# A change to a kernel

A Trainium2 kernel in raw Bass. Each change is traced through the code before it is run; then its result is given, and at the end why.

## The inputs

From the reference program:

~~~python
D_MODEL = 1024
BATCH = 1
SEQ = 256
DEPTH = 2
HEAD_DIM = 64
QBLOCK = 128
ROPE_THETA = 10000.0
PLE_DIM = 256
LN_EPS = 1e-5
RMS_EPS = 1e-6
NEG = -1e30
BIG = 1e30
A_HEADS = 8
IDX_HEADS = 8
IDX_DIM = 64
DSA_TOPK_MAX = 256
B_HEADS = 8
CMP_LEN = 32
CMP_STRIDE = 16
SEL_LEN = 32
SEL_BLOCKS_MAX = 8
WINDOW = 512
C_HEADS = 16
FORGET_BIAS_INIT = 3.0
N_EXPERTS = 64
TOP_K = 8
N_GROUPS = 8
TOPK_GROUPS = 4
D_EXPERT = 256
ROUTED_SCALE = 2.5
EXPERT_BLOCK = 256
N_EVEN = (DEPTH + 1) // 2
N_ODD = DEPTH // 2
ALPHA = (2.0 * DEPTH) ** 0.25
BETA = (8.0 * DEPTH) ** -0.25
MIX_A = A_HEADS * HEAD_DIM
MIX_B = B_HEADS * HEAD_DIM
MIX_EVEN = MIX_A + MIX_B
MIX_ODD = C_HEADS * HEAD_DIM
EVEN_SPLITS = (MIX_A, HEAD_DIM, HEAD_DIM, IDX_HEADS * IDX_DIM, IDX_DIM, IDX_HEADS, MIX_B, 6 * HEAD_DIM, 3 * B_HEADS)
EVEN_COLS = sum(EVEN_SPLITS)
ODD_SPLITS = (MIX_ODD, MIX_ODD, MIX_ODD, C_HEADS)
ODD_COLS = sum(ODD_SPLITS)
kernel_name = 'hybrid_dsa_nsa_fox_moe_trunk'
~~~

The reference program's inputs, by name, type and shape:

~~~text
x: float32 [1, 256, 1024]
p: float32 [2, 1, 256, 256]
ev_w_in: float32 [1, 1024, 2144]
ev_b_gate: float32 [1, 24]
ev_cmp_pos_k: float32 [1, 32, 64]
ev_cmp_w1_k: float32 [1, 2048, 64]
ev_cmp_w2_k: float32 [1, 64, 64]
ev_cmp_pos_v: float32 [1, 32, 64]
ev_cmp_w1_v: float32 [1, 2048, 64]
ev_cmp_w2_v: float32 [1, 64, 64]
ev_w_o: float32 [1, 1024, 1024]
od_w_in: float32 [1, 1024, 3088]
od_b_f: float32 [1, 16]
od_w_o: float32 [1, 1024, 1024]
ln1_g: float32 [2, 1024]
ln1_b: float32 [2, 1024]
ln2_g: float32 [2, 1024]
ln2_b: float32 [2, 1024]
router_w: float32 [2, 1024, 64]
router_bias: float32 [2, 64]
exp_w1: float32 [2, 64, 1024, 256]
exp_w3: float32 [2, 64, 1024, 256]
exp_w2: float32 [2, 64, 256, 1024]
sh_w1: float32 [2, 1024, 256]
sh_w3: float32 [2, 1024, 256]
sh_w2: float32 [2, 256, 1024]
ple_w_gate: float32 [2, 1024, 1024]
ple_w_proj: float32 [2, 256, 1024]
ple_norm_g: float32 [2, 1024]
~~~

## The kernel

This version passes the check below. Parts that the changes do not touch are left out, as marked.

~~~python
from contextlib import ExitStack
import numpy as np
import concourse.bass as bass
from concourse import mybir
ALU = mybir.AluOpType
ACT = mybir.ActivationFunctionType
F32 = mybir.dt.float32
F32R = mybir.dt.float32r
BF16 = mybir.dt.bfloat16
AX_X = mybir.AxisListType.X
P = 128
D = 1024
DC = D // P
SEQ = 256
NT = SEQ // P
DEPTH = 2
# ... lines 17 to 49 left out
PIECE = 512
# ... lines 51 to 105 left out
def build_trunk(nc, a, out):
    with ExitStack() as ctx:
# ... lines 108 to 110 left out
        def sem(name):
            if name not in sems:
                sems[name] = ctx.enter_context(nc.semaphore(name))
            return sems[name]
        ps = ctx.enter_context(nc.psum_tensor("ps", [P, 8, 512], F32))
        ring = sb("ring", RING, SLOT)
        const = sb("const", C_END)
        x_tok = sb("x_tok", NT, D)
        xT = sb("xT", DC, SEQ)
# ... lines 120 to 127 left out
        roped = sb("roped", NT, 2048)
# ... lines 129 to 150 left out
        scores = roped[:, :, :].rearrange("p t n -> p (t n)").rearrange("p (u n) -> p u n", u=4)
        cmp_w1 = o_tok[:, :, :].rearrange("p t n -> p (t n)").rearrange("p (l f) -> p l f", l=CMP_LEN)
        h_silu_all = roped[:, 0, 0:512]
        h_all = roped[:, 0, 512:1024]
        y_acc = o_tok
# ... lines 156 to 170 left out
        xe_even = (xT[:, :, :].rearrange("p a n -> p (a n)").rearrange("p (c n) -> p c n", c=DC // 2),
# ... lines 172 to 181 left out
        shared_w2 = ((small[:, 0:PIECE], small[:, PIECE:D]), (selbias_flat, tmp_o))
        extra_w3 = proj_flat[:, NT * D:2 * NT * D].rearrange("p (c f) -> p c f", c=DC)
        extra_w1 = x_tok[:, :, :].rearrange("p t n -> p (t n)").rearrange("p (c f) -> p c f", c=DC)
        roped_flat = roped[:, :, :].rearrange("p t n -> p (t n)")
        extra_w2 = ((roped_flat[:, 2944:2944 + PIECE], roped_flat[:, 2944 + PIECE:2944 + D]),
                    (h_silu_all, router_w[:, :, :].rearrange("p c n -> p (c n)")))
        h_silu = roped[:, 0, 1536:1792]
        h_exp = roped[:, 0, 1792:2048]
# ... lines 190 to 192 left out
        chosen = roped[:, 1, 0:128].rearrange("p (t n) -> p t n", t=NT)
        place = roped[:, 1, 128:256].rearrange("p (t n) -> p t n", t=NT)
        gates_over = roped[:, 1, 256:384].rearrange("p (t n) -> p t n", t=NT)
# ... lines 196 to 203 left out
        rstd = rows[:, 42:43]
# ... lines 205 to 216 left out
        var_eps = rows[:, 488:489]
        newton = rows[:, 489:490]
# ... lines 219 to 230 left out
        proj_pieces = {
            0: [(512, 1024), (1024, 1536), (1536, 2048), (2048, EVEN_COLS), (0, 512)],
            1: [(3 * D, ODD_COLS)] + [(c, c + PIECE) for c in range(0, 3 * D, PIECE)],
# ... lines 234 to 236 left out
        for L in range(DEPTH):
# ... lines 238 to 240 left out
            for n, (c0, c1) in enumerate(proj_pieces[L % 2]):
                static_item([piece(w_in, c0, c1)], ("proj_mm", L, n))
            for n in range(2):
                static_item([piece_by_head(w_o, n * PIECE, (n + 1) * PIECE)], ("wo_mm", L, n))
# ... lines 245 to 247 left out
            static_item([((0, 2 * D), (2, D), a["ple_w_proj"][L].rearrange("(p c) n -> p c n", c=2))], ("ple_mm", L, 0))
            for n in range(2):
                static_item([piece_by_head(a["ple_w_gate"][L], n * PIECE, (n + 1) * PIECE)], ("ple_mm", L, 1 + n))
        def release_value(rel):
# ... lines 252 to 258 left out
            return sem(f"ple_mm{L}"), NT * 2 + n if n else NT
        loaded, w1_loaded_at, down_loaded_at = [], [], []
        total, w1_total, down_total = [0] * RING, [0] * RING, [0] * RING
        for k, (parts, (_, _, e)) in enumerate(items):
# ... lines 263 to 278 left out
        UP_N = DC * FE
# ... lines 280 to 288 left out
        LAST_BANK = (2, 6)
# ... lines 290 to 293 left out
        def rope_views(t, src, n, dst):
            to = o_tok if src == QA else roped
            if src == KS:
                return (proj[:, t, KS:KS + 4 * HD].rearrange("p (n q h k) -> p n q h k", n=2, q=2, h=2)[:, :, 0],
                        roped[:, t, dst * HD:(dst + 4) * HD].rearrange("p (n q h k) -> p n q h k", n=2, q=2, h=2)[:, :, 0],
# ... lines 299 to 302 left out
        def rope(eng, step, src, dst, cs, sn, tmp, rows_=P):
# ... lines 304 to 311 left out
            return eng.tensor_tensor(dst[:, :, 1, :], dst[:, :, 1, :], tmp, ALU.add)
# ... lines 313 to 319 left out
        FIRST_SCORES = (2, 2)
        def out_bank(what, g):
            return (6 if g < 2 else 7) if what == "fox" else (6 if what == "dsa" else 7)
        BRANCH = {"sel": (20, 28, VS), "win": (20, 30, VW), "dsa": (0, 8, VA)}
        def n_keys(t):
# ... lines 325 to 330 stand in the diff
            def up_load(slot, w1, w3):
                gate_load(slot, w1)
                lin_load(slot, w3)
            def gate_load(slot, w1):
                sp.dma_start(ring[:, slot, 0:UP_N], w1.rearrange(rows_of, c=DC)).then_inc(w1_loaded[slot], 16)
# ... lines 336 to 342 left out
            def shared_load(L):
# ... lines 344 to 350 left out
                for half in range(2):
                    sp.dma_start(shared_w2[1][half], rows_f[:, 1, half * PIECE:(half + 1) * PIECE]).then_inc(sem("shared_w2_loaded"), 16)
# ... lines 353 to 359 left out
            def extra_down_load(L, e):
                rows_f = a["exp_w2"][L, e].rearrange("(p f) n -> p f n", f=2)
                for f in range(2):
                    if f:
                        sp.wait_ge(sem("shared_h"), NT * (L + 1))
                    for half in range(2):
                        sp.dma_start(extra_w2[f][half], rows_f[:, f, half * PIECE:(half + 1) * PIECE]).then_inc(sem("extra_loaded"), 16)
# ... lines 367 to 372 left out
            sp.dma_start(x_tok[:, 0, :], a["x"][0, 0:P, :]).then_inc(sem("x_loaded0"), 16)
            sp.dma_start(ident, a["const"][:, C_ID:C_ID + P]).then_inc(sem("ident_loaded"), 16)
            for L in range(DEPTH):
# ... lines 376 to 378 left out
                while k < end:
                    if k == e0 + UNROLL:
                        def two_slots(s, c0, c1):
                            return ring[:, s:s + 2, c0:c1] if s + 1 < RING else ring[:, s::1 - RING, c0:c1]
                        def pair_load(i, u, halves=False):
                            s = (e0 + u) % RING
                            e = i * UNROLL + u
                            two = slice(e, e + 2) if isinstance(i, int) else bass.ds(e, 2)
# ... lines 387 to 413 left out
                            elif halves:
# ... lines 415 to 417 left out
                                for half in range(2):
                                    cols = slice(half * UP_N // 2, (half + 1) * UP_N // 2)
                                    sp.dma_start(two_slots(s, UP_N + cols.start, UP_N + cols.stop),
                                                 a["exp_w3"][L, two].rearrange("e (p c) f -> p e (c f)", c=DC)[:, :, cols])\
# ... lines 422 to 442 left out
                            for half in range(2):
                                cols = slice(half * PIECE, (half + 1) * PIECE)
                                for b in range(2):
                                    w2 = ring[:, (s + b) % RING, DOWN0:DOWN0 + 2 * D].rearrange("p (c f) -> p c f", c=2)
                                    sp.dma_start(w2[:, :, cols], a["exp_w2"][L, e + b].rearrange("(p c) f -> p c f", c=2)[:, :, cols])\
# ... lines 448 to 470 left out
                    if k == e0 + NE + 1:
                        sp.wait_ge(sem("exp_up"), L * PAIRS + PAIRS - 4)
                        sp.wait_ge(sem("gb_used"), NT * (3 * L + 1))
                        for n, row in enumerate(("ln2_g", "ln2_b")):
# ... lines 475 to 481 left out
                    elif k == 0:
# ... lines 483 to 485 left out
                        sp.dma_start(x_tok[:, 1, :], a["x"][0, P:SEQ, :]).then_inc(sem("x_loaded1"), 16)
                        sp.dma_start(slot_view(k, n, c)[:, DC // 2:DC, :], src[:, DC // 2:DC, :]).then_inc(w_loaded[0], 16)
                    else:
                        for (lo, hi), (c, n), src in parts:
                            sp.dma_start(slot_view(k, n, c), src).then_inc(w_loaded[k % RING], 16)
                    if k == 0:
                        sp.dma_start(const[:, P:C_END], a["const"][:, P:C_END]).then_inc(sem("const_loaded"), 16)
# ... lines 493 to 502 stand in the diff
            pool.wait_ge(w_loaded[1], loaded[1])
            pool.dma_start(bgate[:, :], a["ev_b_gate"][0].partition_broadcast(P)).then_inc(sem("bias_loaded"), 16)
            pool.dma_start(fox_b[:, :], a["od_b_f"][0].partition_broadcast(P)).then_inc(sem("bias_loaded"), 16)
            pe_t = qkT[:, 16, 0:2 * HD]
            pool.dma_start(pe_t[0:CMP_LEN, 0:HD], a["ev_cmp_pos_k"][0]).then_inc(sem("cmp_loaded"), 16)
# ... lines 508 to 537 left out
            for n, (src, heads, dst) in enumerate(((KA, 1, 8), (QB, 8, 20), (KS, 2, 28), (QA, 8, 0))):
# ... lines 539 to 545 left out
                ins.then_inc(sem("roped"), 1)
                pool.wait_ge(sem("roped"), n + 1)
            def rope_late_queries(part):
# ... lines 549 to 552 left out
                if part == 0:
                    pool.wait_ge(sem("proj_t1_0"), 5)
                    step(pool.tensor_tensor(tmp, q[:, :, 1, :], sn8, ALU.mult))
                elif part == 1:
                    step(pool.tensor_tensor(d, q, c.to_broadcast([P, 8, 2, 32]), ALU.mult))
                elif part == 2:
                    step(pool.tensor_tensor(d[:, :, 0, :], d[:, :, 0, :], tmp, ALU.subtract))
                else:
                    step(pool.tensor_tensor(tmp, q[:, :, 0, :], sn8, ALU.mult))
                    pool.tensor_tensor(d[:, :, 1, :], d[:, :, 1, :], tmp, ALU.add).then_inc(sem("roped"), 1)
                    pool.wait_ge(sem("roped"), 5)
            for L in range(DEPTH):
                if L:
                    load_layer(L)
                for v, (what, t, g) in enumerate(UNITS[L % 2]):
                    K = n_keys(t)
                    pool.wait_ge(sem("sc_coef"), FIRST_UNIT[L] + v + 1)
                    part = scores[:, v % 4, 0:4 * K].rearrange("p (s k) -> p s k", s=4)
                    pool.tensor_tensor(part, part, coef[:, v % 4, :].unsqueeze(2).to_broadcast([P, 4, K]), ALU.mult)\
# ... lines 572 to 574 left out
                for t in range(NT):
                    pool.wait_ge(sem("x_high"), NT * L + t + 1)
                    pool.tensor_tensor(x_lo[:, t, :].rearrange("p (c n) -> p n c", c=DC),
                                       x_tok[:, t, :].rearrange("p (n c) -> p n c", c=DC),
# ... lines 579 to 584 left out
        def _(pe):
# ... lines 586 to 592 left out
            def transpose_normed(L, t, halves=(0, 1)):
                for half in halves:
                    pe.wait_ge(sem("ln2_out"), 2 * NT * L + 2 * t + half + 1)
                    for c in range(4 * half, 4 * half + 4):
                        ins = pe.transpose(ps[:, LAST_BANK[t] + half, (c % 4) * P:(c % 4 + 1) * P],
                                           x_tok[:, t, c * P:(c + 1) * P], ident)
                    if t == 0 and half == 0:
                        ins.then_inc(sem("xT_tp_half"), 1)
                ins.then_inc(sem("xT_tp"), 1)
            def wait_chunk(j, t, c):
                if c == 0 and t == 0:
                    pe.wait_ge(sem("xT_half"), j + 1)
                elif c == (DC // 2 if t == 0 else 0):
                    wait_tile("xT", j, t)
# ... lines 607 to 610 left out
            def unit_scores(L, u):
                what, t, g = UNITS[L % 2][u]
                K = n_keys(t)
                if u >= 2:
                    pe.wait_ge(sem("sc_exp"), FIRST_UNIT[L] + u - 1)
                for j in range(2):
                    heads = [(unit_slots(g)[2 * half + j], slice(HD * half, HD * half + HD),
                              ps[:, 2 * (u % 2) + half, j * K:(j + 1) * K]) for half in range(2)]
                    for h, r, o in heads:
                        q0, k0, _ = BRANCH.get(what, (0, 2 * 8 + 2 * (h // 2), None))
                        ins = pe.matmul(o, qkT[r, (q0 + h) // 2 if what != "fox" else h // 2, t * P:(t + 1) * P],
                                        qkT[r, k0 // 2, 0:K], start=j == 0, stop=False, skip_group_check=True)
                    if what == "fox":
                        for h, r, o in heads:
                            ins = pe.matmul(o, aug_q[r, h // 2, t * P:(t + 1) * P], aug_k[r, 0:K],
                                            start=False, stop=False, skip_group_check=True)
# ... lines 627 to 630 left out
                for half in range(2):
# ... lines 632 to 636 left out
                    ins = pe.matmul(o[:, :, K - n:K], ident_bf, mask.unsqueeze(1).to_broadcast([P, 2, n]),
                                    start=False, stop=True, skip_group_check=True)
                ins.then_inc(sem("sc_mm"), 1)
            def attention(L):
# ... lines 641 to 643 left out
                for u in range(U + 4):
                    if L == 0 and u == 5:
                        pe.wait_ge(sem("roped"), 4)
# ... lines 647 to 656 left out
                    if L == 0 and u == 9:
                        pe.wait_ge(sem("roped"), 5)
# ... lines 659 to 678 left out
                    if L == 0 and u in CMP_STEP:
                        tt = CMP_STEP.index(u)
                        pe.wait_ge(sem("cmp_pT_copied"), 1)
                        for j in range(4):
                            pe.matmul(ps[:, 7, j * P:(j + 1) * P], v_bd[:, j * P:(j + 1) * P], small_pT[:, tt, :],
                                      start=False, stop=False, skip_group_check=True)
                    if u >= 4:
# ... lines 686 to 694 left out
                        opened.add((bank, t))
                        c0 = (2 * g % 4) * P
                        for c in range(t + 1):
                            if what == "fox":
                                for j in range(2):
                                    for half in range(2):
                                        h = unit_slots(g)[2 * half + j]
                                        ins = pe.matmul(ps[half * HD:(half + 1) * HD, bank, c0 + j * P:c0 + (j + 1) * P],
                                                        v_fox[:, c, h * HD:(h + 1) * HD], probs[:, 2 * half + j, c, :],
                                                        start=first and c == 0 and j == 0, stop=c == t, skip_group_check=True)
                            else:
                                for half in range(2):
                                    ins = pe.matmul(ps[half * HD:(half + 1) * HD, bank, c0:c0 + 2 * P],
                                                    proj[:, c, BRANCH[what][2]:BRANCH[what][2] + HD],
                                                    probs[:, 2 * half:2 * half + 2, c, :],
                                                    start=first and c == 0, stop=c == t, skip_group_check=True)
# ... lines 711 to 727 left out
            def router(L, t):
                wait_tile("xT", 3 * L + 1, t)
# ... lines 730 to 762 left out
            for L in range(DEPTH):
                if L % 2 == 0:
# ... lines 765 to 767 left out
                    def project_first():
# ... lines 769 to 781 left out
                        wait_tile("xT", 3 * L, 0)
# ... lines 783 to 788 left out
                        wait_tile("xT", 3 * L, 1)
# ... lines 790 to 870 left out
                    pe.wait_ge(sem("roped"), 3)
# ... lines 872 to 876 left out
                else:
                    kf, kq = first_item[L], first_item[L] + 1
                    for t in range(NT):
# ... lines 880 to 889 left out
                        for b in range(4):
                            if b == 2 and t == 0:
                                pe.wait_ge(sem(f"ple_out{L - 1}"), 4)
# ... lines 893 to 988 left out
                def gather(o, j, bank=0, halves=(0, 1)):
                    if j == 0:
                        pe.wait_ge(sem("sel_built"), o + (O0 + 1))
                    for c in halves:
                        by_tile = ps[:, bank + c, :].rearrange("p (e t s) -> p e t s", e=8, t=NT)
                        for t in range(NT):
                            for part in (x_hi, x_lo):
                                ins = pe.matmul(by_tile[:, :, t, :], part[:, t, (2 * j + c) * P:(2 * j + c + 1) * P],
                                                sel[:, t, :].rearrange("p (e s) -> p e s", e=8),
                                                start=(part is x_hi), stop=(part is x_lo), skip_group_check=True)
# ... lines 999 to 1062 left out
                def exp_down(m, par, first, by_half=False):
# ... lines 1064 to 1073 left out
                    def down_rows(b, f, half):
                        if m in (RING // 2, AGAIN // 2) and b == 0:
                            return extra_w2[f][half]
                        return views[b][:, f, half * PIECE:(half + 1) * PIECE]
# ... lines 1078 to 1091 left out
                def tile_rows(t):
                    return slice(t * SLOTS, (t + 1) * SLOTS)
                def scatter(m, half, par, bank=6):
# ... lines 1095 to 1102 left out
                    for part in (y_hi, y_lo):
                        for t in range(NT):
                            ins = pe.matmul(ps[:, bank + t, :], selT[tile_rows(t), par, :],
                                            part[tile_rows(t), half * PIECE:(half + 1) * PIECE],
                                            start=(part is y_hi), stop=(part is y_lo))
# ... lines 1108 to 1164 left out
                for half in range(2):
                    cols = slice(half * PIECE, (half + 1) * PIECE)
# ... lines 1167 to 1170 left out
                    for t in range(NT):
                        rows_t = tile_rows(t)
                        if half == 0:
                            for part in (y_hi, y_lo):
                                ins = pe.matmul(ps[:, LAST_BANK[t] + half, :], selT[rows_t, 1, :], part[rows_t, cols],
                                                start=(part is y_hi), stop=(part is y_lo))
                        else:
                            ins = pe.matmul(ps[:, LAST_BANK[t] + half, :], selT[rows_t, 1, :].bitcast(F32),
                                            y_last[rows_t, :], start=True, stop=True)
                        ins.then_inc(sem("scattered_half") if half == 0 else sem("scattered"), 1)
                with pe.If(flag > 0):
# ... lines 1182 to 1184 left out
                    for t in range(NT):
                        for c in range(DC):
                            ins = pe.transpose(ps[:, 2 * t + c // 4, (c % 4) * P:(c % 4 + 1) * P], x_tok[:, t, c::DC], ident)
# ... lines 1188 to 1199 left out
                for t in range(NT):
                    for half in range(2):
                        for c in range(2):
                            ins = pe.matmul(ps[:, PLE_BANK[t] + half, :], ple_pT[:, c, t * P:(t + 1) * P],
                                            w[:, c, half * PIECE:(half + 1) * PIECE], start=(c == 0), stop=(c == 1))
                    ins.then_inc(sem(f"ple_mm{L}"), 1)
                transpose_normed(L, 0)
                for t in range(NT):
                    for n in range(2):
                        if n == 1 and t == 1 and L + 1 < DEPTH:
                            pe.wait_ge(sem(f"ple_out{L}"), 2)
                            transpose_tile(x_tok, 0)
# ... lines 1212 to 1225 stand in the diff
                if t == 0:
                    act.wait_ge(sem("xT_tp_half"), count // NT + 1)
                    act.activation(xT[:, 0:4, 0:P], ps[:, banks[0], :].rearrange("p (c n) -> p c n", c=4),
                                   ACT.Copy).then_inc(sem("xT_half"), 1)
                act.wait_ge(sem("xT_tp"), count + t + 1)
                c0 = 4 if t == 0 else 0
                act.activation(xT[:, c0:c0 + 4, t * P:(t + 1) * P],
                               ps[:, banks[t] + c0 // 4, :].rearrange("p (c n) -> p c n", c=4),
                               ACT.Copy).then_inc(sem(name), 1)
            def attention(L):
                units = UNITS[L % 2]
                U, B = len(units), FIRST_UNIT[L]
                for u in range(U + 4):
                    if L == 0 and u == 0:
                        act.wait_ge(sem("gate_z"), 1)
                        act.activation(gate_sig, gate_sig, ACT.Exp, scale=-1.0).then_inc(sem("gate_e"), 1)
                    if u < U:
                        what, t, g = units[u]
                        K = n_keys(t)
# ... lines 1245 to 1263 left out
                    for n, (bank, t, last, c0) in enumerate(OUTS[L]):
                        if n % 2 == 0 and u == last + 4:
                            act.wait_ge(sem("pv_mm"), B + last + 1)
                            act.activation(xT[:, c0:c0 + 4, t * P:(t + 1) * P],
                                           ps[:, bank, :].rearrange("p (c n) -> p c n", c=4), ACT.Copy).then_inc(sem("oT_act"), 1)
            def copy_queries(t):
                act.wait_ge(sem("qkT_tp"), len(QKT_BATCHES) + t + 1)
                act.activation(qkT[:, 0:4, t * P:(t + 1) * P], ps[:, 5, :].rearrange("p (c n) -> p c n", c=4),
                               ACT.Copy, scale=SCALE).then_inc(sem("qkT_copied"), 1)
            def copy_pairs(m, scale=1.0):
                blocks, bank = QKT_BATCHES[m]
                n = len(blocks)
                act.wait_ge(sem("qkT_tp"), m + 1)
                act.activation(qkT[:, blocks[0]:blocks[0] + n, :],
                               ps[:, bank:bank + 2, :].rearrange("p b (c n) -> p (b c) n", c=2)[:, 0:n, :],
                               ACT.Copy, scale=scale).then_inc(sem("qkT_copied"), 1)
            rs_count = [0]
# ... lines 1281 to 1287 stand in the diff
                    copy_T("xT_act", tp, t)
                tp += NT
                if L % 2 == 0:
                    def copy_tile(j, t):
                        c0, c1 = proj_pieces[0][j]
                        act.wait_ge(sem(f"proj_mm{L}"), 2 * j + t + 1)
# ... lines 1294 to 1306 left out
                    def duplicate(name, need, src):
                        act.wait_ge(sem(name), need)
                        if src == 28:
                            two = roped[:, :, src * HD:(src + 4) * HD].rearrange("p t (n q d) -> p t n q d", n=2, q=2)
                            act.activation(two[:, :, :, 1], two[:, :, :, 0], ACT.Copy).then_inc(sem("dup"), 1)
                            return
                        act.activation(roped[:, :, (src + 1) * HD:(src + 2) * HD], roped[:, :, src * HD:(src + 1) * HD],
# ... lines 1314 to 1324 left out
                    duplicate("roped", 1, 8)
                    index_relu(2)
                    duplicate("roped", 3, 28)
                    act.wait_ge(sem("cmp_h"), 1)
                    act.activation(small[0:HD, 160:160 + N_CMP], ps[0:HD, 4, 0:N_CMP], ACT.Exp, scale=-1.0)
                    act.activation(small[0:HD, 176:176 + N_CMP], ps[0:HD, 5, 0:N_CMP], ACT.Exp, scale=-1.0)\
# ... lines 1331 to 1336 left out
                else:
# ... lines 1338 to 1340 left out
                    act.activation(fox_t, fox_t, ACT.Exp, scale=-1.0).then_inc(sem("fox_e"), 1)
                    act.wait_ge(sem("fox_e"), 1)
                    act.activation(fox_t, fox_t, ACT.Ln, bias=1.0).then_inc(sem("fox_ln"), 1)
                    for j in range(4):
                        act.wait_ge(sem(f"proj_mm{L}"), NT + 2 * j + 1)
                        act.activation(qkT[:, 4 * j:4 * j + 2, :], ps[:, 2 * j % 4, :], ACT.Copy, scale=SCALE if j < 2 else 1.0)\
                           .then_inc(sem(f"proj_t0_{L}"), 1)
                    for j in range(2):
                        act.wait_ge(sem(f"proj_mm{L}"), NT + 8 + 2 * j + 1)
                        act.activation(v_fox[:, 0, j * PIECE:(j + 1) * PIECE], ps[:, 4 + 2 * j, :], ACT.Copy)\
# ... lines 1351 to 1356 left out
                def x_high(t):
                    act.wait_ge(sem("ln1_out"), NT * L + t + 1)
                    act.activation(x_hi[:, t, :].rearrange("p (c n) -> p c n", c=DC),
                                   x_tok[:, t, :].rearrange("p (n c) -> p c n", c=DC), ACT.Copy).then_inc(sem("x_high"), 1)
                def router_exp(t):
                    act.wait_ge(sem("router_mm"), NT * L + t + 1)
                    act.activation(sig[:, t, :], ps[:, 6 + t, 0:NE], ACT.Exp, scale=-1.0).then_inc(sem("router_e"), 1)
                def y_begin(t):
                    act.activation(y_acc[:, t, :], x_tok[:, t, :], ACT.Copy, scale=ALPHA).then_inc(sem("y_begun"), 1)
# ... lines 1366 to 1414 left out
                def y_high_by_half(m):
                    act.wait_ge(sem("scattered"), 2 * m + 2 * M0)
                    act.wait_ge(sem("down_half"), L + 1)
                    act.activation(y_hi[:, 0:PIECE], ps[:, 4, :], ACT.Copy).then_inc(sem("y_high_half"), 1)
# ... lines 1419 to 1438 left out
                for j, bank in enumerate((0, 6, 4, 0)):
# ... lines 1440 to 1454 left out
                with act.If(flag > 0):
                    act.wait_ge(sem(f"over_xT_tp{L}"), 1)
                    for t in range(NT):
                        ins = act.activation(xT[:, :, t * P:(t + 1) * P],
# ... lines 1459 to 1464 left out
                copy_T("xT_act", tp, 0, LAST_BANK)
                for t in range(NT):
                    act.wait_ge(sem(f"ple_mm{L}"), t + 1)
                    act.activation(roped[:, t, 0:D], ps[:, PLE_BANK[t]:PLE_BANK[t] + 2, :], ACT.Square,
                                   accum_out=ple_ss[:, t:t + 1]).then_inc(sem("ple_sq"), 1)
                rsqrt_guess()
                copy_T("xT_act", tp, 1, LAST_BANK)
                tp += NT
                rsqrt_guess()
# ... lines 1474 to 1485 stand in the diff
            rs_count = [0]
            chain = sem("dve_step")
            def seq(ins):
                step[0] += 1
                ins.then_inc(chain, 1)
                dve.wait_ge(chain, step[0])
            def copy_T(name, count, bank=2):
                for t in range(1, NT):
                    dve.wait_ge(sem("xT_tp"), count + t + 1)
                    dve.tensor_copy(xT[:, 4:8, t * P:(t + 1) * P],
                                    ps[:, bank + 1, :].rearrange("p (c n) -> p c n", c=4))\
                       .then_inc(sem(name), 1)
            def topk_round(n):
                t = n // 8
                K = n_keys(t)
                s = selbias[:, t, 0:K]
                causal = const[:, C_CAUSAL + SEQ - K:C_CAUSAL + SEQ]
                if n % 8 == 0:
                    seq(dve.scalar_tensor_tensor(s, s, IDX_SCALE, causal, ALU.mult, ALU.add))
                seq(dve.max(best8, s))
                seq(dve.match_replace(s, best8, s, TAKEN))
                if n % 8 == 7:
                    seq(dve.tensor_scalar(s, s, TAKEN, 1.0, ALU.is_equal, ALU.subtract))
                    dve.scalar_tensor_tensor(selected_bf[t], s, -NEG, causal, ALU.mult, ALU.add).then_inc(sem("selected"), 1)
            def branch_gates():
                dve.wait_ge(sem("gate_e"), 1)
                seq(dve.tensor_scalar(gate_sig, gate_sig, 1.0, None, ALU.add))
                seq(dve.reciprocal(gate_sig, gate_sig))
            def cmp_probs():
                dve.wait_ge(sem("cmp_e"), 1)
                seq(dve.tensor_reduce(cmp_m, cmp_all, AX_X, ALU.add))
# ... lines 1517 to 1523 left out
            def compressed_max():
                dve.wait_ge(sem("cmp_sc"), 1)
                for t in range(NT):
                    ins = dve.scalar_tensor_tensor(
# ... lines 1528 to 1530 left out
                        ALU.mult, ALU.add)
                seq(ins)
                seq(dve.tensor_reduce(cmp_m, cmp_all, AX_X, ALU.max, negate=True))
                dve.tensor_tensor(cmp_all, cmp_all, cmp_m.unsqueeze(2).to_broadcast([P, 16, CMP_PAD]), ALU.add)\
                   .then_inc(sem("cmp_sub"), 1)
            def unit_max(L, u):
                K = n_keys(UNITS[L % 2][u][1])
# ... lines 1538 to 1543 left out
            def attention(L):
                units = UNITS[L % 2]
                U, B = len(units), FIRST_UNIT[L]
                for u in range(U + 4):
# ... lines 1548 to 1577 left out
                    for n, (bank, t, last, c0) in enumerate(OUTS[L]):
                        if n % 2 == 1 and u == last + 4:
                            dve.wait_ge(sem("pv_mm"), B + last + 1)
                            dve.tensor_copy(xT[:, c0:c0 + 4, t * P:(t + 1) * P],
                                            ps[:, bank, :].rearrange("p (c n) -> p c n", c=4)).then_inc(sem("oT_dve"), 1)
            def rsqrt(v, scale, eps):
                variance(v, scale, eps)
# ... lines 1585 to 1597 stand in the diff
                s = sig[:, t, :]
                dve.wait_ge(sem("router_e"), NT * L + t + 1)
                seq(dve.tensor_scalar(s, s, 1.0, None, ALU.add))
                seq(dve.reciprocal(s, s))
                seq(dve.tensor_tensor(sb_, s, router_b[:, :], ALU.add))
# ... lines 1603 to 1605 left out
                seq(dve.tensor_tensor(gscore, gmax[:, :, 0], gmax[:, :, 1], ALU.add))
# ... lines 1607 to 1612 left out
                seq(dve.scalar_tensor_tensor(sb3, gm, -NEG, sb3, ALU.mult, ALU.add))
# ... lines 1614 to 1618 left out
                seq(dve.tensor_reduce(rstd, g1, AX_X, ALU.add))
                seq(dve.reciprocal(rstd, rstd))
                dve.tensor_scalar(g1, g1, rstd, ROUTED_SCALE, ALU.mult, ALU.mult).then_inc(sem("router_dve"), 1)
# ... lines 1622 to 1626 left out
            def normed(L, which, t, src, loaded_rows, need):
# ... lines 1628 to 1630 left out
                seq(dve.scalar_tensor_tensor(x_tok[:, t, :], src[:, t, :], mean_var[:, 0:1], gb_row[:, 0, :], ALU.subtract, ALU.mult))
                rsqrt_end()
                for half in range(1 if which == 1 else 2):
                    cols = slice(0, D) if which == 1 else slice(half * PIECE, (half + 1) * PIECE)
                    seq(dve.scalar_tensor_tensor(x_tok[:, t, cols], x_tok[:, t, cols], rstd, gb_row[:, 1, cols], ALU.mult, ALU.add))
                    dve.engine_nop().then_inc(sem(f"ln{which}_out"), 1)
                dve.engine_nop().then_inc(sem("gb_used"), 1)
            def first_norm(L):
                for t in range(NT):
                    for half in range(2):
                        xs = x_tok[:, t, half * PIECE:(half + 1) * PIECE]
# ... lines 1642 to 1644 left out
                        seq(dve.scalar_tensor_tensor(xs, xs, ALPHA, ps[:, 2 * t + half, :], ALU.mult, ALU.add))
                        seq(dve.bn_stats(stats[:, t, half, :], xs))
                    normed(L, 1, t, x_tok, sem("gb_loaded"), 32 * (2 * L + 1))
            def second_norm(L, t):
                normed(L, 2, t, y_acc, sem("ln2_loaded"), 32 * (L + 1))
# ... lines 1650 to 1652 left out
            for L in range(DEPTH):
# ... lines 1654 to 1658 left out
                if L % 2 == 0:
# ... lines 1660 to 1666 left out
                    def compressed_blocks():
# ... lines 1668 to 1671 left out
                        for half in range(2):
                            rows_l = slice(half * CMP_STRIDE, (half + 1) * CMP_STRIDE)
                            ins = dve.tensor_tensor(cmp_blk[:, rows_l, :], strides[:, :, half:half + N_CMP],
                                                    peT[:, rows_l].unsqueeze(2).to_broadcast([P, CMP_STRIDE, N_CMP]), ALU.add)
                        ins.then_inc(sem("cmp_blk"), 1)
                    def compressed_silu():
                        dve.wait_ge(sem("cmp_exp"), 1)
                        seq(dve.tensor_scalar(small[0:HD, 160:192], small[0:HD, 160:192], 1.0, None, ALU.add))
# ... lines 1680 to 1683 left out
                    for n in range(NT * HEADS):
                        t, h = n // HEADS, n % HEADS
                        K = n_keys(t)
# ... lines 1687 to 1690 left out
                        else:
                            ins = dve.scalar_tensor_tensor(selbias[:, t, 0:K], relu_buf[:, n % 8, 0:K], w,
                                                           selbias[:, t, 0:K], ALU.mult, ALU.add)
# ... lines 1694 to 1720 left out
                    dve.tensor_tensor(gate_sig.rearrange("p (t n) -> p t n", t=NT), proj[:, :, GB:GB + 24],
                                      bgate[:, :].unsqueeze(1).to_broadcast([P, NT, 24]), ALU.add).then_inc(sem("gate_z"), 1)
# ... lines 1723 to 1729 left out
                else:
# ... lines 1731 to 1733 left out
                    dve.tensor_tensor(z.rearrange("p (t n) -> p t n", t=NT), ps[:, 4, 0:NT * FOX_HEADS].rearrange("p (t n) -> p t n", t=NT),
                                          fox_b[:, :].unsqueeze(1).to_broadcast([P, NT, FOX_HEADS]), ALU.add)\
# ... lines 1736 to 1759 left out
                    seq(dve.scalar_tensor_tensor(d2, d2, is_part[1], d1, ALU.mult, ALU.add))
                    seq(dve.scalar_tensor_tensor(d3, d3, is_part[2], d2, ALU.mult, ALU.add))
                    dve.tensor_scalar(aug_k, d3, is_k, is_q, ALU.mult, ALU.add)
                    seq(dve.tensor_scalar(aug_d, d3, is_q, is_k, ALU.mult, ALU.add))
# ... lines 1764 to 1766 left out
                    for j in range(2):
# ... lines 1768 to 1770 left out
                        dve.tensor_copy(v_fox[:, 1, j * PIECE:(j + 1) * PIECE], ps[:, 4 + 2 * j + 1, :])\
# ... lines 1772 to 1786 left out
                def one_hot(dst, o):
                    cols = slice(8 * o, 8 * o + 8) if isinstance(o, int) else bass.ds(8 * o, 8)
                    for t in range(NT):
                        own = (dst[:, t, :].rearrange("p (e s) -> p e s", e=8) if dst is sel else
                               dst[:, :, t, :].rearrange("p u (b s) -> p u b s", b=2))
                        slots = place[:, t, cols]
# ... lines 1793 to 1823 left out
                def add_y(m, half, bank=6):
                    ys = y_acc[:, :, half * PIECE:(half + 1) * PIECE]
# ... lines 1826 to 1830 left out
                    dve.tensor_tensor(ys, ps[:, bank:bank + 2, :], ys, ALU.add).then_inc(sem("y_added"), 1)
# ... lines 1832 to 1835 left out
                def add_shared(q):
                    cols = slice(q % 2 * PIECE, (q % 2 + 1) * PIECE)
                    ys = y_acc[:, q // 2, cols]
                    dve.wait_ge(sem("shared_down"), 4 * L + q + 1)
                    dve.tensor_tensor(ys, ps[:, 1, :], ys, ALU.add).then_inc(sem("shared_added"), 1)
                    dve.wait_ge(sem("shared_added"), 4 * L + q + 1)
                def y_low_by_half(m):
                    dve.wait_ge(sem("y_high_half"), L + 1)
                    dve.tensor_tensor(y_lo[:, 0:PIECE], ps[:, 4, :], y_hi[:, 0:PIECE], ALU.subtract).then_inc(sem("y_split"), 1)
                def add_last(t, half):
                    bank = LAST_BANK[t]
                    ys = y_acc[:, t, half * PIECE:(half + 1) * PIECE]
                    if half == 0:
                        dve.wait_ge(sem("scattered_half"), NT * L + t + 1)
                        seq(dve.tensor_tensor(ys, ps[:, bank + half, :], ys, ALU.add))
                    else:
                        dve.wait_ge(sem("scattered"), 2 * (M0 + PAIRS - 1) + t + 1)
                        dve.tensor_tensor(ys, ps[:, bank + half, :], ys, ALU.add).then_inc(sem("y_added"), 1)
                        dve.wait_ge(sem("y_added"), 2 * (M0 + PAIRS - 1) + t + 1)
                def stats_of(t, half):
                    seq(dve.bn_stats(stats[:, t, half, :], y_acc[:, t, half * PIECE:(half + 1) * PIECE]))
                def dve_step(m, o, u, build=True, build_bf=True, add=True, second=6):
                    if add and second:
# ... lines 1859 to 1863 left out
                    if add and not second:
# ... lines 1865 to 1867 left out
                    if add:
# ... lines 1869 to 1884 left out
                dve_step(0, 0, 0, add=False)
# ... lines 1886 to 1900 left out
                with dve.If(flag > 0):
                    for t in range(NT):
                        dve.tensor_tensor(x_tok[:, t, :].rearrange("p (n c) -> p n c", c=DC),
                                          x_hi[:, t, :].rearrange("p (c n) -> p n c", c=DC).bitcast(F32),
                                          x_lo[:, t, :].rearrange("p (c n) -> p n c", c=DC).bitcast(F32), ALU.add).then_inc(sem(f"over_h{L}"), 1)
                    with dve.Fori(0, NE) as e:
# ... lines 1907 to 1909 left out
                        for t in range(NT):
                            ins = dve.scalar_tensor_tensor(y_acc[:, t, :], ps[:, 2 * t:2 * t + 2, :].rearrange("p b n -> p (b n)"),
                                                           gates_over[:, t, bass.ds(e, 1)], y_acc[:, t, :], ALU.mult, ALU.add)
                        ins.then_inc(sem(f"over_added{L}"), 1)
                    dve.wait_ge(sem(f"over_added{L}"), NE)
                    for half in range(2):
                        dve.bn_stats(stats[:, 0, half, :], y_acc[:, 0, half * PIECE:(half + 1) * PIECE])                           .then_inc(sem(f"over_added{L}"), 1)
# ... lines 1917 to 1922 left out
                copy_T("xT_dve", tp, LAST_BANK[1])
                tp += NT
                for t in range(NT):
                    dve.wait_ge(sem("ple_sq"), NT * L + t + 1)
                    rsqrt(ple_ss[:, t:t + 1], 1.0 / D, RMS_EPS)
                    dve.wait_ge(sem("gb_loaded"), 32 * (2 * L + 2))
                    seq(dve.scalar_tensor_tensor(y_acc[:, t, :], ps[:, PLE_BANK[t]:PLE_BANK[t] + 2, :].rearrange("p b n -> p (b n)"),
                                                 rstd, gb_row[:, 0, :], ALU.mult, ALU.mult))
# ... lines 1931 to 1941 stand in the diff
        'ple_w_proj', 'ple_norm_g']
def kernel(**inputs):
    import numpy as _np
    import concourse.bacc as _bacc
    from concourse import mybir as _mybir
# ... lines 1947 to 1957 left out
~~~

## The check

Each version is built for the chip and then run in the instruction-level simulator with its race detector on. The run must end, and the outputs must be finite and agree with the reference within bounds. A version can fail by a data race, a semaphore race, a deadlock, NaN or inf, wrong values, a read of memory that it has not written, or a refusal by the build. The simulator fills memory that was never written with NaN and refuses most reads of bytes that still belong to an earlier tile.

## Change 1, to the kernel above

~~~diff
--- before.py
+++ after.py
@@ -325,6 +325,13 @@
             return (t + 1) * P
         def unit_slots(g):
             return [4 * g + 2 * j + parity for parity in range(2) for j in range(2)]
+        def out_parts(L, t, half):
+            whole = slice(half * PIECE, (half + 1) * PIECE)
+            if L + 1 < DEPTH or t + 1 < NT or half == 0:
+                return [whole]
+            return [slice(c, c + PIECE // 2) for c in range(whole.start, whole.stop, PIECE // 2)]
+        def part_bank(t, half, part):
+            return LAST_BANK[t] + half if part == 0 else LAST_BANK[0] + 1
         @block.sync
         def _(sp):
             rows_of = "(p c) f -> p (c f)"
@@ -493,10 +500,10 @@
                     k += 1
             for t in range(NT):
                 for half in range(2):
-                    sp.wait_ge(sem(f"ple_out{DEPTH - 1}"), 2 * t + half + 1)
-                    cols = slice(half * PIECE, (half + 1) * PIECE)
-                    sp.dma_start(out[0, t * P:(t + 1) * P, cols], x_tok[:, t, cols]).then_inc(sem("out_stored"), 16)
-            sp.wait_ge(sem("out_stored"), 32 * NT)
+                    for n, cols in enumerate(out_parts(DEPTH - 1, t, half)):
+                        sp.wait_ge(sem(f"ple_out{DEPTH - 1}"), 2 * t + half + n + 1)
+                        sp.dma_start(out[0, t * P:(t + 1) * P, cols], x_tok[:, t, cols]).then_inc(sem("out_stored"), 16)
+            sp.wait_ge(sem("out_stored"), 32 * NT + 16)
         @block.gpsimd
         def _(pool):
             pool.memset(small[:, 0:1024], 0.0).then_inc(sem("small_zero"), 1)
@@ -1212,14 +1219,18 @@
                         if t == 0:
                             wait_item(pe, kp + 1 + n)
                         w = slot_view(kp + 1 + n, PIECE, DC)
-                        for c in range(DC):
-                            if n == 1 and t == 0 and c == DC - 2:
-                                transpose_normed(L, 1)
-                            if n == 0:
-                                wait_chunk(3 * L + 2, t, c)
-                            ins = pe.matmul(ps[:, LAST_BANK[t] + n, :], xT[:, c, t * P:(t + 1) * P], w[:, c, :],
-                                            start=(c == 0), stop=(c == DC - 1))
-                        ins.then_inc(sem(f"ple_mm{L}"), 1)
+                        for i, part in enumerate(out_parts(L, t, n)):
+                            cols = slice(part.start - n * PIECE, part.stop - n * PIECE)
+                            if i:
+                                pe.wait_ge(sem(f"ple_out{L}"), 2)
+                            for c in range(DC):
+                                if n == 1 and t == 0 and c == DC - 2:
+                                    transpose_normed(L, 1)
+                                if n == 0:
+                                    wait_chunk(3 * L + 2, t, c)
+                                ins = pe.matmul(ps[:, part_bank(t, n, i), cols], xT[:, c, t * P:(t + 1) * P], w[:, c, cols],
+                                                start=(c == 0), stop=(c == DC - 1), skip_group_check=True)
+                            ins.then_inc(sem(f"ple_mm{L}"), 1)
         @block.scalar
         def _(act):
             def copy_T(name, count, t, banks=(0, 2)):
@@ -1281,7 +1292,7 @@
             def rsqrt_guess():
                 rs_count[0] += 1
                 act.wait_ge(sem("var_ready"), rs_count[0])
-                act.activation(rstd, var_eps, ACT.Sqrt).then_inc(sem("rstd_guess"), 1)
+                act.activation(rstd, var_eps, ACT.Sqrt, scale=-2.0).then_inc(sem("rstd_guess"), 1)
             tp = 0
             for L in range(DEPTH):
                 for t in range(1 if L else 0, NT):
@@ -1474,12 +1485,13 @@
                 rsqrt_guess()
                 for t in range(NT):
                     for half in range(2):
-                        act.wait_ge(sem(f"ple_mm{L}"), NT + 2 * t + half + 1)
-                        act.wait_ge(sem("ple_sq"), NT * (L + 1))
                         if t == 1 and half == 1 and L + 1 < DEPTH:
                             copy_T("xT_act", tp, 0)
-                        act.activation(roped[:, t, half * PIECE:(half + 1) * PIECE], ps[:, LAST_BANK[t] + half, :], ACT.Sigmoid)\
-                           .then_inc(sem("ple_sig"), 1)
+                        for n, cols in enumerate(out_parts(L, t, half)):
+                            act.wait_ge(sem(f"ple_mm{L}"), NT + 2 * t + half + n + 1)
+                            act.wait_ge(sem("ple_sq"), NT * (L + 1))
+                            act.activation(roped[:, t, cols], ps[:, part_bank(t, half, n), cols.start - half * PIECE:cols.stop - half * PIECE],
+                                           ACT.Sigmoid).then_inc(sem("ple_sig"), 1)
         @block.vector
         def _(dve):
             step = [0]
@@ -1585,13 +1597,12 @@
                 rsqrt_end()
             def variance(v, scale, eps):
                 rs_count[0] += 1
-                dve.tensor_scalar(var_eps, v, scale, eps, ALU.mult, ALU.add).then_inc(sem("var_ready"), 1)
+                dve.tensor_scalar(var_eps, v, -0.5 * scale, -0.5 * eps, ALU.mult, ALU.add).then_inc(sem("var_ready"), 1)
             def rsqrt_end():
                 dve.wait_ge(sem("rstd_guess"), rs_count[0])
                 seq(dve.reciprocal(rstd, rstd))
                 seq(dve.tensor_scalar(newton, rstd, rstd, var_eps, ALU.mult, ALU.mult))
-                seq(dve.tensor_scalar(newton, newton, -0.5, 1.5, ALU.mult, ALU.add))
-                seq(dve.tensor_tensor(rstd, rstd, newton, ALU.mult))
+                seq(dve.scalar_tensor_tensor(rstd, newton, 1.5, rstd, ALU.add, ALU.mult))
             def choose(L, t):
                 if t == 0:
                     dve.wait_ge(sem("layer_loaded"), 48 * (L + 1))
@@ -1931,11 +1942,11 @@
                     dve.engine_nop().then_inc(sem("gb_used"), 1)
                 for t in range(NT):
                     for half in range(2):
-                        cols = slice(half * PIECE, (half + 1) * PIECE)
-                        dve.wait_ge(sem("ple_sig"), 2 * NT * L + 2 * t + half + 1)
-                        seq(dve.tensor_tensor(y_acc[:, t, cols], y_acc[:, t, cols], roped[:, t, cols], ALU.mult))
-                        dve.tensor_tensor(x_tok[:, t, cols], x_tok[:, t, cols], y_acc[:, t, cols], ALU.add)\
-                           .then_inc(sem(f"ple_out{L}"), 1)
+                        for n, cols in enumerate(out_parts(L, t, half)):
+                            dve.wait_ge(sem("ple_sig"), 2 * NT * L + 2 * t + half + n + 1)
+                            seq(dve.tensor_tensor(y_acc[:, t, cols], y_acc[:, t, cols], roped[:, t, cols], ALU.mult))
+                            dve.tensor_tensor(x_tok[:, t, cols], x_tok[:, t, cols], y_acc[:, t, cols], ALU.add)\
+                               .then_inc(sem(f"ple_out{L}"), 1)
 _INS = ['x', 'p', 'ev_w_in', 'ev_b_gate', 'ev_cmp_pos_k', 'ev_cmp_w1_k', 'ev_cmp_w2_k', 'ev_cmp_pos_v',
         'ev_cmp_w1_v', 'ev_cmp_w2_v', 'ev_w_o', 'od_w_in', 'od_b_f', 'od_w_o', 'ln1_g', 'ln1_b', 'ln2_g', 'ln2_b',
         'router_w', 'router_bias', 'exp_w1', 'exp_w3', 'exp_w2', 'sh_w1', 'sh_w3', 'sh_w2', 'ple_w_gate',
~~~

### Trace

1. The hunks, in order.
- Hunk 1 adds `out_parts` and `part_bank`: column slices of 512 or 256, banks `LAST_BANK[t] + half` or `LAST_BANK[0] + 1`.
- Hunk 2 (SP): stores loop over parts; waits on `ple_out1` gain `+ n`; `out_stored` final wait becomes `32 * NT + 16`.
- Hunk 3 (PE): gate matmuls loop over parts; new wait `ple_out{L} >= 2` for `i > 0`; bank from `part_bank`; `skip_group_check=True`; `ple_mm{L}` incremented per part.
- Hunk 4 (ACT): `Sqrt` gains `scale=-2.0`; touches `var_eps`, `rstd`.
- Hunk 5 (ACT): Sigmoid per part into `roped`; waits on `ple_mm`, `ple_sq` move below `copy_T`; `ple_sig` per part.
- Hunk 6 (DVE): `var_eps` scaled by -0.5; two Newton instructions become one.
- Hunk 7 (DVE): final multiply and add per part; `ple_sig` wait and `ple_out` increment per part.

2. `out_parts` by hand. `if L + 1 < DEPTH or t + 1 < NT or half == 0` returns the whole slice. Only L=1, t=1, half=1 splits: `range(512, 1024, 256)` gives [512:768] and [768:1024]. `LAST_BANK = (2, 6)`, so part 0 uses bank 7 and part 1 uses bank 3. PE `cols` are 0:256 and 256:512. ACT reads `cols.start - half * PIECE`, also 0:256 and 256:512. Banks and columns match between writer and reader. Shapes: output [128, 256], `w[:, c, cols]` 256 wide.

3. Counts on `ple_mm1`. The projection gives 2 increments (t=0, 1). The gate groups then give 3 (t0,n0), 4 (t0,n1), 5 (t1,n0), 6 (part 0), 7 (part 1). ACT waits `NT + 2*t + half + n + 1`: 3, 4, 5, 6, 7. These agree. For L=0, n and i are always 0, so the values are 3 to 6 as before.
Does `release_value` depend on the old total? It returns `NT * 2 + n if n else NT`. For the first gate piece n=1 gives 5, its last use (t1,n0). For the second piece n=2 gives 6. At L=1 value 6 now marks part 0, while part 1 still reads that slot. This matters only if a later load reuses the slot. The second gate piece of the last layer is the last `static_item` in the printed list, so no printed load follows it. At L=0, where loads do follow, 6 is still the last reader.

4. Counts on `ple_sig`. L=0 gives 1 to 4. L=1 gives 5, 6, 7, 8, 9. DVE waits `2*NT*L + 2*t + half + n + 1`: at L=1 these are 5, 6, 7, 8, 9. Each value has one ACT instruction that reaches it, and each wait matches the columns read from `roped`.

5. Counts on `ple_out1` and `out_stored`. DVE increments five times. SP waits 1, 2, 3, then `2+1+0+1 = 4` and 5, storing [512:768] and [768:1024] after their adds. Five DMAs of 16 give 80, and `32*2 + 16 = 80`. The only printed wait on `out_stored` is the full count, so no partial sum can meet it. `ple_out0` stays at 4 increments, matching `pe.wait_ge(sem(f"ple_out{L - 1}"), 4)`.

6. Is bank 3 free when part 1 writes it? Its previous user is group (t0,n1), read whole by the Sigmoid that raises `ple_sig` to 6. DVE waits `ple_sig >= 6`, then raises `ple_out1` to 2. PE executes `pe.wait_ge(sem(f"ple_out{L}"), 2)` before the part 1 matmuls. So the read of bank 3 is complete. An earlier reader of bank 3 is ACT's `copy_T` for t=0 (`banks[0] + 4 // 4`). PE's `wait_chunk` at `c == DC // 2` calls `wait_tile` during (t0,n0), before any later write of bank 3. The value of `PLE_BANK` is left out; banks 2, 3, 6, 7 are taken by `transpose_normed` and the gate groups in this phase.

7. Can that wait deadlock? `ple_out1 = 2` needs `ple_sig = 6`, which needs `ple_mm1 = 4` and `ple_sq = 4`. All PE instructions behind those counts come before the wait. DVE first passes `copy_T("xT_dve", ...)`, which needs the t=1 transposes, issued inside (t0,n1) at c=6, also earlier. No cycle forms. The older wait `ple_out{L} >= 2` is guarded by `L + 1 < DEPTH` and the new one by `i`, so they never both occur.

8. Bank collision at the tail. The Trainium skill, "PSUM — Partial Sum Buffer", states that two engines on one bank and quadrant collide even at disjoint columns. While ACT reads bank 7 columns 0:256 after `ple_mm1 = 6`, PE writes bank 3. ACT reads bank 3 only after 7. No PE write follows. The two parts therefore never share a bank. Accumulation: `start=(c == 0)` on part 1 clears bank 3's bits, and the group there was finished and read; columns 256:512 are overwritten and then accumulated over c=1..7.

9. `transpose_normed(L, 1)` and `wait_chunk` sit under t == 0 or n == 0, where there is one part, so each still runs once. Part 1 reads `xT[:, c, 128:256]`, already waited for in (t1,n0).

10. The moved waits in hunk 5. At L=0, t=1, half=1, `copy_T("xT_act", tp, 0)` now runs before `ple_mm0 >= 6` and `ple_sq >= 2`. What did these waits order? `copy_T` writes `xT[:, 0:4, 0:P]` after `xT_tp_half` and `xT[:, 4:8, 0:P]` after `xT_tp`, reading banks 0 and 1.
- The (t1,n1) matmuls read `xT[:, c, 128:256]` and write bank 7. Both are disjoint from the copy.
- Readers of `xT[:, :, 0:128]` are the t=0 groups, counts 3 and 4. ACT has already passed `ple_mm0 >= 5` at (t1,half0), and matmuls complete in program order per "TensorE: Matmul & The Clock Gate".
- The earlier ACT write of the same columns was waited for by PE before count 3.
- `ple_sq >= 2` was passed on the three earlier trips.
- Progress: `transpose_tile(x_tok, 0)` follows `ple_out0 >= 2`, which needs Sigmoids 1 and 2, both earlier on ACT.
The body of `transpose_tile` is left out. The Sigmoid still has both waits directly before it.

11. Arithmetic. With a = v·scale + eps, `var_eps` is now -0.5·a. ACT computes `Sqrt(-2.0 * var_eps)` = sqrt(a), since the scale applies before the function ("ScalarE: Activation LUTs"); the argument is positive, and the factors are powers of two. Then r = 1/sqrt(a), `newton` = r·r·(-0.5a), and `rstd` = (newton + 1.5)·r. The old code gave r·(1.5 - 0.5·r²·a), the same expression. `variance` is the only printed writer of `var_eps`, and `rsqrt_guess` and `rsqrt_end` its only printed readers. The head of `normed` is left out.

12. Legality of the fused instruction. `scalar_tensor_tensor(rstd, newton, 1.5, rstd, add, mult)` has two SBUF inputs, `rows[:, 489:490]` and `rows[:, 42:43]`, starting at the same partition, fp32, with an immediate scalar. The output aliases in1 exactly, element for element. It stays in `seq`, so it follows the write of `newton` by semaphore and later readers of `rstd` follow it. The removed `seq` drops one `dve_step` increment, counted by `step[0]`, which adjusts itself.

13. Weighing. All semaphore counts agree across five parts, the Newton step is algebraically unchanged, and no space is added. The riskiest new access is part 1's write to bank 3, closed by `pe.wait_ge(sem(f"ple_out{L}"), 2)`; next is the earlier `copy_T`, closed by the wait for `ple_mm0 >= 5` one trip before. The forecast is a pass.

Verdict before the run: it passes the check (chance of passing: 88 in 100).

### Result

The version passed the check. It also gave the right result on a Trainium2 chip.

## Why change 1 passed

A near version failed with a data race:

~~~text
PsumBankConflict: PSUM bank conflict (core 0): Activation READ(ps) and the earlier PE WRITE(ps) both use PSUM bank 7, partitions 0-31, and nothing orders them: the earlier instruction is PE instruction #5764 and engine Activation is only synchronized with PE instructions through #5756.
Prior Instruction I-7786 :  PE Matmult out=[dt.float32@ps_set+3840:[[4096, 128], [1, 256]]] in=[dt.float32@ring_set+9984:[[24576, 128], [1, 256]], dt.float32@xT_set+1920:[[2048, 128], [1, 128]]] start_tensor_calc=False stop_tensor_calc=True tile_size=(128, 128) tile_position=(0, 0)  update:S[ple_mm1]++1
[cut]
~~~

From that version to this one:

~~~diff
--- before.py
+++ after.py
@@ -331,4 +331,6 @@
                 return [whole]
             return [slice(c, c + PIECE // 2) for c in range(whole.start, whole.stop, PIECE // 2)]
+        def part_bank(t, half, part):
+            return LAST_BANK[t] + half if part == 0 else LAST_BANK[0] + 1
         @block.sync
         def _(sp):
@@ -1218,6 +1220,8 @@
                             wait_item(pe, kp + 1 + n)
                         w = slot_view(kp + 1 + n, PIECE, DC)
-                        for part in out_parts(L, t, n):
+                        for i, part in enumerate(out_parts(L, t, n)):
                             cols = slice(part.start - n * PIECE, part.stop - n * PIECE)
+                            if i:
+                                pe.wait_ge(sem(f"ple_out{L}"), 2)
                             for c in range(DC):
                                 if n == 1 and t == 0 and c == DC - 2:
@@ -1225,5 +1229,5 @@
                                 if n == 0:
                                     wait_chunk(3 * L + 2, t, c)
-                                ins = pe.matmul(ps[:, LAST_BANK[t] + n, cols], xT[:, c, t * P:(t + 1) * P], w[:, c, cols],
+                                ins = pe.matmul(ps[:, part_bank(t, n, i), cols], xT[:, c, t * P:(t + 1) * P], w[:, c, cols],
                                                 start=(c == 0), stop=(c == DC - 1), skip_group_check=True)
                             ins.then_inc(sem(f"ple_mm{L}"), 1)
@@ -1487,5 +1491,5 @@
                             act.wait_ge(sem(f"ple_mm{L}"), NT + 2 * t + half + n + 1)
                             act.wait_ge(sem("ple_sq"), NT * (L + 1))
-                            act.activation(roped[:, t, cols], ps[:, LAST_BANK[t] + half, cols.start - half * PIECE:cols.stop - half * PIECE],
+                            act.activation(roped[:, t, cols], ps[:, part_bank(t, half, n), cols.start - half * PIECE:cols.stop - half * PIECE],
                                            ACT.Sigmoid).then_inc(sem("ple_sig"), 1)
         @block.vector
~~~

The riskiest place is the split of the last gate group (L=1, t=1, half=1) into two parts of 256 columns. ScalarE reads part 0 once `ple_mm1` reaches 6, while TensorE is still writing part 1. The rule comes from the Trainium skill, "PSUM — Partial Sum Buffer": two engines on one bank and quadrant collide even at disjoint columns, and it measured this on trn2.

`part_bank` keeps the rule: part 0 goes to bank 7, part 1 to `LAST_BANK[0] + 1`, bank 3. `pe.wait_ge(sem(f"ple_out{L}"), 2)` makes bank 3 reusable. That count follows `ple_sig` reaching 6, the Sigmoid that read bank 3. No run shown here writes part 1 to bank 3 without this wait.

The near version wrote both parts to `ps[:, LAST_BANK[t] + n, cols]`. Its message names bank 7 and a matmul at offset 3840 = 7·512 + 256, 256 wide, which increments `ple_mm1`: the last matmul of part 1. ScalarE was synchronized only through #5756, eight instructions before #5764, which matches the eight matmuls of part 1. The reader is therefore likely the Sigmoid of part 0, on columns 0:256. Message and skill page agree. Before the split, one increment covered the whole bank, so the Sigmoid's wait protected it.

The trace in hindsight. Step 8 decided it: part 0 in bank 7, part 1 in bank 3, closed by the bank and quadrant rule that the near version broke. Steps 6 and 7 closed the reuse of bank 3. The counts in steps 3 to 5 recompute: `ple_mm1` to 7, `ple_sig` to 9, 80 on `out_stored`. Several steps rested on left-out lines: step 3 on how `release_value` is used and on no later ring load, step 6 on `PLE_BANK` and `wait_tile`, step 10 on `transpose_tile`, step 11 on the head of `normed`. The race-free run and the right result on the chip settle these doubts for this input.

To carry over. When a matmul group is split by columns so that another engine can read the first part early, check that the parts lie in different PSUM banks, since disjoint columns do not prevent a collision. Then find the wait that orders the borrowed bank's last reader before the new write.
